# A change to a kernel

A Trainium2 kernel in raw Bass. Each change is traced through the code before it is run; then its result is given, and at the end why.

## The inputs

From the reference program:

~~~python
D_MODEL = 1024
BATCH = 1
SEQ = 512
DEPTH = 1
DEC_BATCH = 8
DEC_SEQ = 4
PAST_LEN = 1024
PAGE_SIZE = 128
NSA_HEADS = 16
NSA_GROUPS = 4
NSA_HPG = NSA_HEADS // NSA_GROUPS
NSA_DK = D_MODEL // NSA_HEADS
CMP_BLOCK = 32
CMP_STRIDE = 16
CMP_HID = 4 * NSA_DK
SEL_BLOCK = 64
N_SEL = 16
WINDOW = 512
FORCE_BONUS = 1e4
N_KV_SLOTS = 4
DIFF_HEADS = 8
DIFF_DD = D_MODEL // (2 * DIFF_HEADS)
DIFF_DV = 2 * DIFF_DD
D_FF = 4 * D_MODEL
NUM_BUCKETS = 32
MAX_DISTANCE = 128
Q_BLOCK = 128
EPS = 1e-6
NEG_INF = -1e30
TINY = 1e-30
SPLIT_SIZES = (NSA_HEADS * NSA_DK, 6 * NSA_GROUPS * NSA_DK, 3 * NSA_HEADS,
               2 * DIFF_HEADS * DIFF_DD, 2 * DIFF_HEADS * DIFF_DD, DIFF_HEADS * DIFF_DV,
               D_MODEL, D_MODEL)
SPLIT_POINTS = tuple(int(v) for v in np.cumsum(SPLIT_SIZES)[:-1])
N_IN = int(sum(SPLIT_SIZES))
kernel_name = "nsa_diffattn_gated_hybrid_step"
~~~

The reference program's inputs, by name, type and shape:

~~~text
x_prompt: float32 [1, 512, 1024]
x_sample: float32 [8, 4, 1024]
cache_nsa_kv: float32 [1, 80, 128, 4, 4, 64]
cache_diff_kv: float32 [1, 80, 128, 2, 8, 128]
cache_nsa_win: float32 [1, 8, 512, 2, 4, 64]
page_table: int32 [8, 8]
rel_bias_table: float32 [32, 24]
attn_norm: float32 [1, 1024]
w_in: float32 [1, 1024, 7728]
nsa_q_gain: float32 [1, 64]
nsa_k_gain: float32 [1, 64]
cmp_pe_k: float32 [1, 32, 64]
cmp_w1_k: float32 [1, 2048, 256]
cmp_w2_k: float32 [1, 256, 64]
cmp_pe_v: float32 [1, 32, 64]
cmp_w1_v: float32 [1, 2048, 256]
cmp_w2_v: float32 [1, 256, 64]
diff_q_gain: float32 [1, 64]
diff_k_gain: float32 [1, 64]
lambda_q1: float32 [1, 64]
lambda_k1: float32 [1, 64]
lambda_q2: float32 [1, 64]
lambda_k2: float32 [1, 64]
diff_subln: float32 [1, 128]
w_o: float32 [1, 1024, 1024]
mlp_norm: float32 [1, 1024]
w_up: float32 [1, 1024, 4096]
w_down: float32 [1, 4096, 1024]
~~~

## The kernel

This version passes the check below. Parts that the changes do not touch are left out, as marked.

~~~python
import math
from contextlib import ExitStack
import numpy as np
import concourse.bass as bass
from concourse import mybir
from concourse.alu_op_type import AluOpType as ALU
F32 = mybir.dt.float32
F32R = mybir.dt.float32r
I32 = mybir.dt.int32
ACT = mybir.ActivationFunctionType
AX = mybir.AxisListType
P = 128
D_MODEL = 1024
SEQ = 512
DEC_B, DEC_T = 8, 4
N_DEC = DEC_B * DEC_T
TOKENS = SEQ + N_DEC
PAST = 1024
PAGE = 128
N_PAGES = PAST // PAGE
HEADS, GROUPS, DK = 16, 4, 64
HPG = HEADS // GROUPS
KVW = GROUPS * DK
CMP_BLOCK, CMP_STRIDE, CMP_HID = 32, 16, 256
SEL_BLOCK = 64
# ... lines 26 to 35 left out
KT = D_MODEL // P
QT = SEQ // P
TT = QT + 1
CW = 512
# ... lines 40 to 43 left out
class Chain:
    def __init__(self, eng, sem, base=0):
        self.eng, self.sem, self.base, self.n = eng, sem, base, 0
    def __call__(self, ins):
        self.n += 1
        ins.then_inc(self.sem, 1)
        self.eng.wait_ge(self.sem, self.base + self.n)
class Space:
# ... lines 52 to 54 left out
    def sb(self, name, shape, dt=F32):
        return self.ctx.enter_context(self.nc.sbuf_tensor(f"{self.stage}_{name}", shape, dt))
    def ps(self, name, shape):
        return self.ctx.enter_context(self.nc.psum_tensor(f"{self.stage}_{name}", shape, F32))
    def sem(self, name):
        self.sems.append(self.nc.alloc_semaphore(f"{self.stage}_{name}"))
        return self.sems[-1]
# ... lines 62 to 65 left out
    return bass.AP(tensor=ap.tensor, offset=ap.offset, ap=[[0, n]] + [list(x) for x in ap.ap][-1:])
Q_N, KV_N, G_N = 0, 1024, 2560
Q_D, K_D, V_D, GA, GB = 2608, 3632, 4656, 5680, 6704
CHUNKS = (
# ... lines 70 to 77 left out
NC = len(CHUNKS)
def project(nc, d):
    with ExitStack() as ctx:
        s = Space(nc, ctx, "pj")
        x = s.sb("x", [P, TT, D_MODEL])
        xh = s.sb("xh", [P, KT, SEQ], F32R)
        xl = s.sb("xl", [P, KT, SEQ], F32R)
        xf = s.sb("xf", [P, 2, CW])
        xsam = s.sb("xsam", [P, KT, N_DEC])
        ident = s.sb("ident", [P, P])
# ... lines 88 to 97 left out
        sq = s.sb("sq", [P, 2, CW])
        stat = s.sb("stat", [P, 2, 3, 8])
# ... lines 100 to 103 left out
        ps = s.ps("ps", [P, TT, CW])
        pt = s.ps("pt", [P, 2, CW])
        ssum_set = s.sem("ssum_set")
        gains_in, table_in, heads_in = s.sem("gains_in"), s.sem("table_in"), s.sem("heads_in")
        x_in = [s.sem(f"x_in{t}") for t in range(TT)]
        x_sq, x_rstd, x_scaled = s.sem("x_sq"), s.sem("x_rstd"), s.sem("x_scaled")
        x_turned, x_copied, x_hi, x_ready = s.sem("x_turned"), s.sem("x_copied"), s.sem("x_hi"), s.sem("x_ready")
# ... lines 111 to 117 left out
        squared, summed, rooted = s.sem("squared"), s.sem("summed"), s.sem("rooted")
        y_ready = s.sem("y_ready")
        stored = [s.sem(f"stored{k}") for k in range(3)]
        dve_step, act_step = s.sem("dve_step"), s.sem("act_step")
        block = ctx.enter_context(nc.Block())
        rows = lambda t: P if t < QT else N_DEC
        units = [(c, t) for c in range(NC + 1) for t in (QT, *range(QT))]
        def dests(c, t):
            name, at = (CHUNKS[c][2], CHUNKS[c][3]) if c < NC else ("g", 0)
# ... lines 127 to 144 left out
        def _(sp):
# ... lines 146 to 167 left out
            for n, (c, t) in enumerate(units):
                if t == QT and c + 2 < NC:
                    sp.wait_ge(tile_done, TT * c + 1)
                    at = CHUNKS[c + 2][0]
# ... lines 172 to 185 left out
        def _(act):
# ... lines 187 to 213 left out
            for n, (c, t) in enumerate(units):
# ... lines 215 to 227 left out
                if kind == "gate":
                    act.wait_ge(tile_done, n + 1)
                    if n >= 3:
                        act.wait_ge(stored[n % 3], store_level[n - 3])
# ... lines 232 to 236 left out
        def _(dve):
            step = Chain(dve, dve_step)
            for t in range(TT):
                nc.vector.nop().then_inc(bank_free[t], 1)
            nc.vector.nop().then_inc(w_split, 1)
# ... lines 242 to 258 left out
            for k in range(KT):
                if k + 1 < KT:
                    gained(k + 1)
                dve.wait_ge(x_hi, k + 1)
                nc.vector.tensor_tensor(xl[:, k, :], xf[:, k % 2, :], xh[:, k, :].bitcast(F32),
                                        ALU.subtract).then_inc(x_ready, 1)
# ... lines 265 to 269 left out
            for j in range(4):
                dve.wait_ge(bias_mm, j + 1)
                nc.vector.tensor_copy(brow[:, 389 * j:389 * (j + 1)], ps[0:24, j, 0:389]).then_inc(bias_row, 1)
            def split(c):
                dve.wait_ge(w_hi, c + 1 if c >= 2 else 1)
                nc.vector.tensor_tensor(wl[:, c % 2, :, :], w[:, c % 2, :, :], wh[:, c % 2, :, :].bitcast(F32),
                                        ALU.subtract).then_inc(w_split, 1)
            split(1)
            dve.wait_ge(w_hi, 2)
            nc.vector.tensor_tensor(wgl[:], wg[:], wgh[:].bitcast(F32), ALU.subtract).then_inc(gates_split, 1)
# ... lines 280 to 283 left out
            for n, (c, t) in enumerate(units):
# ... lines 285 to 287 left out
                if kind != "gate":
                    dve.wait_ge(tile_done, n + 1)
                    if n >= 3:
                        dve.wait_ge(stored[k], store_level[n - 3])
                if kind in ("query", "key", "key_value"):
# ... lines 293 to 295 left out
                    dve.wait_ge(squared, n_sq + 1)
                    nc.vector.tensor_reduce(stat[0:a, m, 0, 0:g], sq[0:a, m, 0:b].rearrange("p (g e) -> p g e", e=DK),
                                            AX.X, ALU.add).then_inc(summed, 1)
                    dve.wait_ge(summed, 2 * n_sq + 1)
                    nc.vector.tensor_scalar(stat[0:a, m, 0, 0:g], stat[0:a, m, 0, 0:g], 1.0 / DK, EPS,
                                            ALU.mult, ALU.add).then_inc(summed, 1)
                    if kind == "key_value":
                        raw = (slice(0, P), slice(KVW, CW)) if t < QT else (slice(64, P), slice(0, P))
                        nc.vector.tensor_copy(y[raw[0], k, raw[1]], ps[raw[0], t, raw[1]]).then_inc(dve_step, 1)
                        step.n += 1
                    dve.wait_ge(rooted, n_sq + 1)
                    step(nc.vector.reciprocal(stat[0:a, m, 2, 0:g], stat[0:a, m, 1, 0:g]))
                    row = {"q": 0, "qd": 1, "diff": 2, "nsa": 3, "win": 3}[CHUNKS[c][2]]
# ... lines 309 to 316 left out
                elif kind == "plain":
                    nc.vector.tensor_copy(y[:, k, 0:cols], ps[:, t, 0:cols]).then_inc(bank_free[t], 1)
# ... lines 319 to 321 left out
        def _(pool):
            pool.wait_ge(first_hi, 1)
            nc.gpsimd.tensor_tensor(wl[:, 0, :, :], w[:, 0, :, :], wh[:, 0, :, :].bitcast(F32), ALU.subtract).then_inc(first_split, 1)
        @block.tensor
        def _(pe):
            pe.wait_ge(table_in, 32)
            pe.wait_ge(mask_row, 1)
            for j in range(4):
                pe.matmul(ps[0:24, j, 0:389], tab[:], hot[:, 389 * j:389 * (j + 1)], start=True, stop=True).then_inc(bias_mm, 1)
            pe.wait_ge(gains_in, 16 * 2)
            pe.wait_ge(x_scaled, TT)
            for k in range(KT):
                if k >= 2:
                    pe.wait_ge(x_copied, k - 1)
                for t in range(QT):
                    ins = pe.transpose(pt[:, k % 2, P * t:P * (t + 1)], x[:, t, P * k:P * (k + 1)], ident[:])
                ins.then_inc(x_turned, 1)
            pe.wait_ge(x_copied, KT)
            for k in range(KT):
                ins = pe.transpose(pt[:, 0, N_DEC * k:N_DEC * (k + 1)], x[0:N_DEC, QT, P * k:P * (k + 1)],
                                   ident[0:N_DEC, 0:N_DEC])
# ... lines 343 to 345 left out
            def chunk(u, c, width, hi, lo, raw):
                pe.wait_ge(bank_free[QT], c + 1)
                for k in range(KT):
                    for j in range(4 if width == CW else 1):
                        n = P if width == CW else width
                        ins = pe.matmul(ps[32 * j:32 * j + 32, QT, 0:n], xsam[:, k, :], raw(k)[:, n * j:n * (j + 1)],
                                        start=k == 0, stop=k == KT - 1)
                ins.then_inc(tile_done, 1)
                for t in range(QT):
                    pe.wait_ge(bank_free[t], c + 1)
                    for k in range(KT):
                        xk = slice(P * t, P * (t + 1))
                        pe.matmul(ps[:, t, 0:width], xh[:, k, xk], hi(k), start=k == 0, stop=False)
                        pe.matmul(ps[:, t, 0:width], xh[:, k, xk], lo(k), start=False, stop=False)
                        ins = pe.matmul(ps[:, t, 0:width], xl[:, k, xk], hi(k), start=False, stop=k == KT - 1)
# ... lines 361 to 364 left out
            with pe.Fori(0, NC // 2) as i:
                for u in range(2):
                    pe.wait_ge(w_split, 2 * i + u + 1)
                    full(u, 2 * i + u)
            pe.wait_ge(w_split, NC)
            full(0, NC - 1)
            pe.wait_ge(gates_split, 1)
            chunk(0, NC, 48, lambda k: wgh[:, k, :], lambda k: wgl[:, k, :], lambda k: wg[:, k, :])
def bucket_of(dist):
    exact = BUCKETS // 2
    if dist < exact:
        return dist
    return min(exact + int(math.log(dist / exact) / math.log(MAX_DIST / exact) * (BUCKETS - exact)), BUCKETS - 1)
def bucket_hot():
    hot = np.zeros((BUCKETS + 1, BROW), np.float32)
    for i in range(BROW):
        dist = BTOP - i
        hot[BUCKETS if dist < 0 else bucket_of(dist), i] = 1.0
    return hot
CH = 64
# ... lines 385 to 636 stand in the diff
def lambda_steps(nc, dve, act_exp_done, lam, lv, step, ready):
    for j in range(2):
        step(nc.vector.tensor_tensor(lv[:, j, :], lv[:, 2 * j, :] if j == 0 else lv[:, 2, :],
                                     lv[:, 1, :] if j == 0 else lv[:, 3, :], ALU.mult))
    nc.vector.tensor_reduce(lam[:, 1:3], lv[:, 0:2, :], AX.X, ALU.add).then_inc(ready, 1)
    dve.wait_ge(act_exp_done, 1)
    step(nc.vector.tensor_tensor(lam[:, 0:1], lam[:, 2:3], lam[:, 1:2], ALU.subtract))
    step(nc.vector.tensor_scalar(lam[:, 0:1], lam[:, 0:1], -LAM_INIT, None, ALU.add))
def prompt_attention(nc, d):
    with ExitStack() as ctx:
        s = Space(nc, ctx, "pa")
        q = s.sb("q", [P, 2, QT, HPG * DK])
        ks = s.sb("ks", [P, 2, QT, 2, DK])
        kw = s.sb("kw", [P, 2, QT, 2, DK])
        kc = s.sb("kc", [CHP, 2, 2, DK])
        vs = s.sb("vs", [P, 2, QT, DK])
        vw = s.sb("vw", [P, 2, QT, DK])
        vc = s.sb("vc", [CHP, 2, DK])
        strip = s.sb("strip", [P, 2, HPG, STRIP])
# ... lines 656 to 663 left out
        kc_t = s.sb("kc_t", [P, CHP])
# ... lines 665 to 675 left out
        ident = s.sb("ident", [P, P])
# ... lines 677 to 679 left out
        ps_s = s.ps("ps_s", [P, 4, CW])
        ps_t = s.ps("ps_t", [P, 2, CW])
        ps_o = s.ps("ps_o", [P, 2, CW])
        consts_in, begun, begun_keys = s.sem("consts_in"), s.sem("begun"), s.sem("begun_keys")
# ... lines 684 to 686 left out
        scores_mm, scored, probs, turned, values_mm = (
            s.sem(n) for n in ("scores_mm", "scored", "probs", "turned", "values_mm"))
        p_copied = [s.sem(f"p_copied{k}") for k in range(2)]
        combined, step_sem, lam_dot, lam_exp = s.sem("combined"), s.sem("dve_step"), s.sem("lam_dot"), s.sem("lam_exp")
# ... lines 691 to 696 left out
        NU, NM = HP * QT * 3, HP * QT
        N_BASE, M_BASE = DHEADS * DU, DHEADS * DM
        G_LOADS, H_LOADS = 12, 4
        class Unit:
            def __init__(self, lhs, rhs, bias, width, values, out, clamp, m, br, nbr):
                self.lhs, self.rhs, self.bias, self.width, self.values, self.out = lhs, rhs, bias, width, values, out
                self.clamp, self.m, self.br, self.nbr = clamp, m, br, nbr
        HALF = [slice(DK * x, DK * (x + 1)) for x in range(2)]
        def group_units(u, m0):
            out = []
            for hp in range(HP):
                for t in range(QT):
# ... lines 709 to 711 left out
                    first = P * (QT - 1 - t)
# ... lines 713 to 730 left out
        def _(sp):
            sp.dma_start(ident[:], d["ident"]).then_inc(consts_in, 16)
            for j, name in enumerate(("lambda_q1", "lambda_k1", "lambda_q2", "lambda_k2")):
                sp.dma_start(lv[:, j, :], spread(d[name], P)).then_inc(consts_in, 16)
            sp.dma_start(gain[:], spread(d["diff_subln"], P)).then_inc(consts_in, 16)
            def tok(ap):
                return ap.rearrange("(t p) c -> p t c", p=P)
            def load_group(g, u):
# ... lines 739 to 747 left out
                for dst, src in pairs:
                    sp.dma_start(dst, src).then_inc(g_in[u], 16)
            def load_head(h, u):
                cols = lambda slot: bass.ds(h * P + slot * 1024, P)
                for dst, src in ((dq[:, u, :, :], tok(d["qd"][0:SEQ, cols(0)])), (dk[:, u, :, :], tok(d["diff_p"][:, cols(0)])),
                                 (dv[:, u, :, :], tok(d["diff_p"][:, cols(1)])),
                                 (dstrip[:, u, :], d["toep"][bass.ds(h + HEADS, 1), :, 0:SEQ].rearrange("h p x -> (h p) x"))):
                    sp.dma_start(dst, src).then_inc(h_in[u], 16)
# ... lines 756 to 774 left out
        def _(pool):
# ... lines 776 to 778 left out
            step = Chain(pool, pool_step)
# ... lines 780 to 788 left out
            nc.gpsimd.nop().then_inc(o_sq, 1)
            pool.wait_ge(window_kept, 16)
        @block.tensor
        def _(pe):
# ... lines 793 to 824 left out
            def turn(x, j, n):
                for a in range(2):
                    pe.wait_ge(probs, 2 * n + a + 1)
                    pe.wait_ge(p_copied[a], n + 1)
                    for k, v in enumerate(x.values):
                        r = v.shape[0]
                        ins = pe.transpose(ps_t[0:r, a, P * k:P * (k + 1)], sc[:, j % 4, a, P * k:P * k + r], ident[:])
                    ins.then_inc(turned, 1)
# ... lines 833 to 842 left out
            def run(units, n0, m0, setup):
                for j in range(len(units) + 3):
                    setup(j)
                    if j < len(units):
                        scores(units[j], j, n0 + j)
                    if 2 <= j < len(units) + 2:
                        turn(units[j - 2], j - 2, n0 + (j - 2))
                    if j >= 3:
                        values(units[j - 3], j - 3, n0 + (j - 3), m0)
# ... lines 852 to 865 left out
        def _(act):
            act.wait_ge(lam_dot, 1)
            nc.scalar.activation(lam[:, 1:3], lam[:, 1:3], ACT.Exp).then_inc(lam_exp, 1)
            def exps(x, j, n):
                for a in range(2):
                    act.wait_ge(scored, 2 * n + a + 5)
                    nc.scalar.activation(sc[:, j % 4, a, 0:x.width], sc[:, j % 4, a, 0:x.width], ACT.Exp, scale=-1.0,
                                         bias=nmax[:, j % 4, a:a + 1], accum_out=rsum[:, x.m % 8, a, x.br:x.br + 1]
# ... lines 874 to 879 left out
            def run(units, n0, setup):
                for j in range(len(units) + 2):
                    setup(j)
                    if j < len(units):
                        exps(units[j], j, n0 + j)
                    if j >= 2:
                        copy(units[j - 2], j - 2, n0 + (j - 2))
# ... lines 887 to 902 left out
        def _(dve):
# ... lines 904 to 910 left out
            step = Chain(dve, step_sem)
# ... lines 912 to 956 left out
            def run(units, n0, setup, scale, combine):
                LAG = 4
                for j in range(len(units) + LAG):
                    setup(j)
                    if j < len(units):
                        score(units[j], j, n0 + j)
                    if 2 <= j < len(units) + 2:
                        copy(units[j - 2], j - 2, n0 + (j - 2))
                    if 3 <= j < len(units) + 3 and units[j - 3].br == units[j - 3].nbr - 1:
                        scale(units[j - 3], n0 + (j - 3))
                    if j >= LAG:
                        x = units[j - LAG]
                        if x.br == x.nbr - 1:
                            combine(x, n0 + (j - LAG))
# ... lines 971 to 993 left out
            step = Chain(dve, step_sem, done)
# ... lines 995 to 1001 left out
ROWS = P // 2
NCOL = PAST + DEC_T
CMPS = ROWS
# ... lines 1005 to 1019 left out
        half, dh = (r // 32) % 2, (r % 32) // DEC_T
# ... lines 1021 to 1029 left out
def decode_attention(nc, d):
    with ExitStack() as ctx:
# ... lines 1032 to 1064 left out
        pg = s.sb("pg", [CMPS, P])
# ... lines 1066 to 1069 left out
        table = s.sb("table", [1, DEC_B * N_PAGES], I32)
        ident = s.sb("ident", [P, P])
# ... lines 1072 to 1079 left out
        consts_in, table_in, b_ready, begun, begun_pe = (
            s.sem(n) for n in ("consts_in", "table_in", "b_ready", "begun", "begun_pe"))
# ... lines 1082 to 1088 left out
        turned, scores_mm, scored = s.sem("turned"), s.sem("scores_mm"), s.sem("scored")
# ... lines 1090 to 1096 left out
        step_sem, lam_dot, lam_exp = s.sem("dve_step"), s.sem("lam_dot"), s.sem("lam_exp")
# ... lines 1098 to 1102 left out
        N = len(STEPS)
        assert N % 3 == 0
        EVEN, ODD = (N + 1) // 2, N // 2
        AT = {x: k for k, x in reversed(list(enumerate(STEPS)))}
# ... lines 1107 to 1113 left out
        TURN_CREDIT = N
# ... lines 1115 to 1135 left out
        def _(sp):
# ... lines 1137 to 1153 left out
            with sp.Fori(0, PAIRS) as i:
                def page(b, k):
# ... lines 1156 to 1183 left out
                def load_k(k):
                    first = N * i + AT["dif", k - 2, 3] + 1 + TURN_CREDIT if k >= 2 else N * i + AT["dif", k + 6, 3] + 1
# ... lines 1186 to 1201 left out
        def _(pool):
            with pool.Fori(0, PAIRS) as i:
# ... lines 1204 to 1210 left out
                for b in range(2):
                    for half in range(2):
                        at = ROWS * b + 32 * half + 16 * half
# ... lines 1214 to 1222 left out
        def _(pe):
# ... lines 1224 to 1226 left out
            def turn(i, j):
# ... lines 1228 to 1277 left out
            def multiply(i, j):
# ... lines 1279 to 1282 left out
                if kind in ("sel", "win", "sel_n", "win_n", "cmp", "dif", "dif_n"):
                    bank, at = score_place(kind, k)
# ... lines 1285 to 1528 left out
def finish(nc, d):
    with ExitStack() as ctx:
# ... lines 1531 to 1545 left out
        ident = s.sb("ident", [P, P])
# ... lines 1547 to 1549 left out
        ps = s.ps("ps", [P, 8, CW])
        h_in, consts_in = s.sem("h_in"), s.sem("consts_in")
# ... lines 1552 to 1554 left out
        merged, turned, t_hi, t_lo = s.sem("merged"), s.sem("turned"), s.sem("t_hi"), s.sem("t_lo")
# ... lines 1556 to 1560 left out
        step_sem, zeroed, y_zeroed, second_part = (s.sem(n) for n in ("dve_step", "zeroed", "y_zeroed", "second_part"))
        block = ctx.enter_context(nc.Block())
        rows = lambda t: P if t < QT else N_DEC
        units = [(t, k) for t in range(TT) for k in range(2)]
        NO = 4
        NU = HALF // 256
# ... lines 1567 to 1579 left out
            def load(n):
                if n >= 2:
                    sp.wait_ge(w_split, n - 1)
                src, k = piece(n)
                sp.dma_start(w[:, n % 2, :].rearrange("p (k c) -> p k c", k=k), src).then_inc(w_in[n % 2], 16)
# ... lines 1585 to 1627 left out
            def high_parts(u):
                t, k = units[u % len(units)]
                act.wait_ge(turned, u + 1)
                nc.scalar.activation(th[:, 4 * k:4 * k + 4, P * t:P * t + rows(t)],
                                     ps[:, 6 + u % 2, 0:4 * rows(t)].rearrange("p (k c) -> p k c", k=4),
                                     ACT.Copy).then_inc(t_hi, 1)
# ... lines 1634 to 1678 left out
            def low_parts(u):
                t, k = units[u % len(units)]
                dve.wait_ge(t_hi, u + 1)
                view = (slice(None), slice(4 * k, 4 * k + 4), slice(P * t, P * t + rows(t)))
                nc.vector.tensor_tensor(tl[view], ps[:, 6 + u % 2, 0:4 * rows(t)].rearrange("p (k c) -> p k c", k=4),
                                        th[view].bitcast(F32), ALU.subtract).then_inc(t_lo, 1)
# ... lines 1685 to 1770 left out
            def turn(u):
                t, k = units[u % len(units)]
                pe.wait_ge(merged, u + 1)
                if u >= 2:
                    pe.wait_ge(t_lo, u - 1)
                n = rows(t)
                src = places[u % 4] if u < len(units) else places[u % 2]
                for j in range(4):
                    ins = pe.transpose(ps[:, 6 + u % 2, n * j:n * (j + 1)], src[0:n, 0, P * j:P * (j + 1)],
                                       ident[0:n, 0:n])
                ins.then_inc(turned, 1)
# ... lines 1782 to 1879 left out
    for source, (name, shape) in VIEWS.items():
# ... lines 1881 to 1884 left out
    for name, shape in SCRATCH.items():
        d[name] = nc.dram_tensor(f"scratch_{name}", shape, F32, kind="Internal").ap()
    for name, shape, _ in OUTPUTS:
# ... lines 1888 to 1891 left out
~~~

## The check

Each version is built for the chip and then run in the instruction-level simulator with its race detector on. The run must end, and the outputs must be finite and agree with the reference within bounds. A version can fail by a data race, a semaphore race, a deadlock, NaN or inf, wrong values, a read of memory that it has not written, or a refusal by the build. The simulator fills memory that was never written with NaN and refuses most reads of bytes that still belong to an earlier tile.

## Change 1, to the kernel above

~~~diff
--- before.py
+++ after.py
@@ -385,252 +385,350 @@
 CHP = SEQ // CMP_STRIDE
 JP = CMP_STRIDE // 2
 CHUNKS_PER_PAGE = PAGE // CMP_STRIDE
-XW = GROUPS * P + 2
+PAGES_AT_ONCE = 2 * N_PAGES
+GW = P + PAGES_AT_ONCE
 def compress(nc, d):
     with ExitStack() as ctx:
         s = Space(nc, ctx, "cm")
         raw = s.sb("raw", [P, 2, CMP_STRIDE, 2 * KVW])
-        laid = s.sb("laid", [P, 2, GROUPS, CMP_STRIDE * DK])
-        xh = s.sb("xh", [P, JP, XW], F32R)
-        xl = s.sb("xl", [P, JP, XW], F32R)
+        xh = s.sb("xh", [P, 2, JP // 2, GROUPS, GW], F32R)
+        xl = s.sb("xl", [P, 2, JP // 2, GROUPS, GW], F32R)
+        laid = s.sb("laid", [P, 2, GROUPS, JP * DK])
         w1h = s.sb("w1h", [P, 2, 2 * JP, CMP_HID], F32R)
         w1l = s.sb("w1l", [P, 2, 2 * JP, CMP_HID], F32R)
         w2 = s.sb("w2", [P, 2, 2, DK])
         pe_t = s.sb("pe_t", [P, 2, 2 * JP])
-        pe_row = s.sb("pe_row", [1, 4 * P])
+        pe_rows = s.sb("pe_rows", [P, 4 * P])
         pe_h = s.sb("pe_h", [P, 4])
+        ones = s.sb("ones", [P, P])
         hid = s.sb("hid", [P, 2, 2, CW])
+        hid_p = s.sb("hid_p", [P, 2, CMP_HID])
         ident = s.sb("ident", [P, P])
         gain = s.sb("gain", [P, DK])
         table = s.sb("table", [1, DEC_B * N_PAGES], I32)
         sq = s.sb("sq", [P, KVW])
         stat = s.sb("stat", [P, 3, GROUPS])
         out = s.sb("out", [P, 2, KVW])
-        pt = s.ps("pt", [P, 4, CW])
-        ph = s.ps("ph", [P, 2, CW])
+        pt = s.ps("pt", [P, 2, CW])
+        ph = s.ps("ph", [P, 4, CW])
         pc = s.ps("pc", [P, 2, CW])
-        consts_in, table_in = s.sem("consts_in"), s.sem("table_in")
+        consts_in, pe_in, table_in, filled = s.sem("consts_in"), s.sem("pe_in"), s.sem("table_in"), s.sem("filled")
         w1_in = [s.sem(f"w1_in{k}") for k in range(2)]
-        w1_hi, w1_lo, pe_mm, pe_ready, pads = (s.sem(n) for n in ("w1_hi", "w1_lo", "pe_mm", "pe_ready", "pads"))
+        w1_hi, w1_lo, pe_mm, pe_copied, pe_ready = (s.sem(n) for n in ("w1_hi", "w1_lo", "pe_mm", "pe_copied", "pe_ready"))
+        laid_out = s.sem("laid_out")
         raw_in = [s.sem(f"raw_in{u}") for u in range(2)]
-        laid_out, pe_row_ready = s.sem("laid_out"), s.sem("pe_row_ready")
         turned, x_hi, x_lo = s.sem("turned"), s.sem("x_hi"), s.sem("x_lo")
-        hid_mm, hid_ready, row_mm = s.sem("hid_mm"), s.sem("hid_ready"), s.sem("row_mm")
+        wrapped_hi, wrapped_lo, half_done = s.sem("wrapped_hi"), s.sem("wrapped_lo"), s.sem("half_done")
+        hid_mm, hid_ready, hid_turned, row_mm = s.sem("hid_mm"), s.sem("hid_ready"), s.sem("hid_turned"), s.sem("row_mm")
         squared, summed, rooted, step_sem, out_ready = (
             s.sem(n) for n in ("squared", "summed", "rooted", "dve_step", "out_ready"))
         stored = [s.sem(f"stored{k}") for k in range(2)]
         block = ctx.enter_context(nc.Block())
-        T_UNIT = 2 * GROUPS
-        N_UNITS = DEC_B
+        N_PAIRS = DEC_B // 2
+        N_UNITS = 2 * N_PAIRS
+        HALVES = 2 * N_UNITS
+        BANKS = 4 * HALVES
         w1 = [d[f"cmp_w1_{x}"].rearrange("(k p) n -> p k n", p=P) for x in "kv"]
-        raw_w1 = [laid[:, k, :, :].rearrange("p g c -> p (g c)").rearrange("p (k n) -> p k n", n=CMP_HID) for k in range(2)]
+        raw_w1 = [raw[:, 1, :, :].rearrange("p j e -> p (j e)")[:, 4096 * k:4096 * (k + 1)].rearrange("p (k n) -> p k n", n=CMP_HID)
+                  for k in range(2)]
+        XP = JP * (P + 2)
+        xph, xpl = [[x[:, 0, :, :, :].rearrange("p j g c -> p (j g c)")[:, XP * k:XP * (k + 1)].rearrange("p (j c) -> p j c", j=JP)
+                     for k in range(2)] for x in (xh, xl)]
         nsa_chunks = d["cache_nsa"].rearrange("n (c j) e -> n c j e", j=CMP_STRIDE)
         nsa_p_chunks = d["nsa_p"].rearrange("(c j) e -> c j e", j=CMP_STRIDE)
+        rows_of = lambda n: P if n < N_UNITS else CHP
+        def half_read(v):
+            return (hid_mm, v + 1) if v % 2 else (half_done, v // 2 + 1)
         @block.sync
         def _(sp):
             sp.dma_start(table[:], d["page_table"]).then_inc(table_in, 16)
-            sp.dma_start(ident[:], d["ident"]).then_inc(consts_in, 16)
+            for k in range(2):
+                sp.dma_start(raw_w1[k], w1[k]).then_inc(w1_in[k], 16)
+            with nc.allow_non_contiguous_dma("the position embedding, by contraction row"):
+                for k, x in enumerate("kv"):
+                    sp.dma_start(pe_t[:, k, :], d[f"cmp_pe_{x}"].rearrange("l e -> (l e)").rearrange("(k p) -> p k", p=P)
+                                 ).then_inc(pe_in, 16)
+            sp.dma_start(ident[:], d["ident"]).then_inc(pe_in, 16)
+            sp.wait_ge(table_in, 16)
+            def load(pair):
+                for at in range(4):
+                    for i in range(at, PAGES_AT_ONCE, 4):
+                        page = sp.value_load(table[0:1, PAGES_AT_ONCE * pair + i:PAGES_AT_ONCE * pair + i + 1],
+                                             min_val=0, max_val=d["cache_nsa"].shape[0] - 1)
+                        sp.dma_start(raw[i:P:PAGES_AT_ONCE, pair % 2, :, :],
+                                     nsa_chunks[bass.ds(page, 1), :, :, 0:2 * KVW].rearrange("n c j e -> (n c) j e")
+                                     ).then_inc(raw_in[pair % 2], 16)
+            def store(n):
+                sp.wait_ge(out_ready, n + 1)
+                if n < N_UNITS:
+                    i = PAGES_AT_ONCE * (n // 2)
+                    dst = d["kc_s" if n % 2 == 0 else "vc_s"].rearrange("(i c) e -> c i e", c=CHUNKS_PER_PAGE)
+                    for c in range(CHUNKS_PER_PAGE):
+                        sp.dma_start(dst[c, i:i + PAGES_AT_ONCE, :], out[PAGES_AT_ONCE * c:PAGES_AT_ONCE * (c + 1), n % 2, :]
+                                     ).then_inc(stored[n % 2], 16)
+                else:
+                    sp.dma_start(d["kc_p" if n % 2 == 0 else "vc_p"], out[0:CHP, n % 2, :]).then_inc(stored[n % 2], 16)
+            load(0)
             sp.dma_start(gain[:], spread(d["nsa_k_gain"], P)).then_inc(consts_in, 16)
             for k, x in enumerate("kv"):
                 sp.dma_start(w2[:, k, :, :], d[f"cmp_w2_{x}"].rearrange("(h p) n -> p h n", p=P)).then_inc(consts_in, 16)
-                with nc.allow_non_contiguous_dma("the position embedding, by contraction row"):
-                    sp.dma_start(pe_t[:, k, :], d[f"cmp_pe_{x}"].rearrange("l e -> (l e)").rearrange("(k p) -> p k", p=P)
-                                 ).then_inc(consts_in, 16)
+            sp.wait_ge(w1_lo, 2)
+            sp.wait_ge(pe_mm, 1)
+            load(1)
+            for pair in range(2, N_PAIRS):
+                sp.wait_ge(laid_out, 4 * (pair - 1))
+                load(pair)
+                store(2 * pair - 4)
+                store(2 * pair - 3)
+            sp.wait_ge(laid_out, 4 * (N_PAIRS - 1))
+            sp.dma_start(raw[0:CHP, 0, :, :], nsa_p_chunks[:, :, 0:2 * KVW]).then_inc(raw_in[0], 16)
+            for n in range(N_UNITS - 4, N_UNITS + 2):
+                store(n)
             for k in range(2):
-                sp.dma_start(raw_w1[k], w1[k]).then_inc(w1_in[k], 16)
-            sp.wait_ge(table_in, 16)
-            def store(n, k, kn):
-                sp.wait_ge(out_ready, n + 3)
-                sp.dma_start(d["kc_s" if k == 0 else "vc_s"][bass.ds(kn * P, P), :], out[:, k, :]).then_inc(stored[k], 16)
-            def load(pair, u):
-                if pair >= 2:
-                    sp.wait_ge(laid_out, 2 * (pair - 1))
-                for b in range(2):
-                    for pg in range(N_PAGES):
-                        page = sp.value_load(table[0:1, bass.ds((2 * pair + b) * N_PAGES + pg, 1)],
-                                             min_val=0, max_val=d["cache_nsa"].shape[0] - 1)
-                        at = CH * b + CHUNKS_PER_PAGE * pg
-                        sp.dma_start(raw[at:at + CHUNKS_PER_PAGE, u, :, :],
-                                     nsa_chunks[bass.ds(page, 1), :, :, 0:2 * KVW].rearrange("n c j e -> (n c) j e")).then_inc(raw_in[u], 16)
-            load(0, 0)
-            load(1, 1)
-            for pair in range(DEC_B // 2):
-                for k in range(2):
-                    store(2 * pair + k, k, pair)
-                if pair + 2 < DEC_B // 2:
-                    load(pair + 2, pair % 2)
-                elif pair + 2 == DEC_B // 2:
-                    sp.wait_ge(laid_out, 2 * (pair + 1))
-                    sp.dma_start(raw[0:CHP, 0, :, :], nsa_p_chunks[:, :, 0:2 * KVW]).then_inc(raw_in[0], 16)
-            for k, name in enumerate(("kc_p", "vc_p")):
-                sp.wait_ge(out_ready, N_UNITS + k + 3)
-                sp.dma_start(d[name], out[0:CHP, k, :]).then_inc(stored[k], 16)
-            for k in range(2):
-                sp.wait_ge(stored[k], 16 * (DEC_B // 2 + 2))
-        FILL = 16 * 2 * N_PAGES
-        PROMPT = [(N_UNITS + k, 0, k, CHP) for k in range(2)]
-        def loop_units(i):
-            return [(4 * i + 2 * u + k, u, k, P) for u in range(2) for k in range(2)]
+                sp.wait_ge(stored[k], 16 * (CHUNKS_PER_PAGE * N_PAIRS + 1))
+        STORED = lambda n: 16 * CHUNKS_PER_PAGE * (n // 2)
+        RAW_LEVEL = lambda pair: 16 * PAGES_AT_ONCE * (pair // 2 + 1)
         @block.scalar
         def _(act):
             for k in range(2):
                 act.wait_ge(w1_in[k], 16)
                 nc.scalar.activation(w1h[:, k, :, :], raw_w1[k], ACT.Copy).then_inc(w1_hi, 1)
+            def high_parts(v):
+                if v >= 2:
+                    act.wait_ge(*half_read(v - 2))
+                for g in range(GROUPS):
+                    i = 4 * v + g
+                    act.wait_ge(turned, i + 1)
+                    nc.scalar.activation(xh[:, v % 2, :, g, 0:P], pt[:, i % 2, :].rearrange("p (j c) -> p j c", j=4),
+                                         ACT.Copy).then_inc(x_hi, 1)
+                act.wait_ge(x_hi, 4 * v + 4)
+                nc.scalar.activation(xh[:, v % 2, :, :, P:GW], xh[:, v % 2, :, :, 1:1 + PAGES_AT_ONCE].bitcast(F32),
+                                     ACT.Copy).then_inc(wrapped_hi, 1)
+            def gelu(n):
+                if n >= 2:
+                    act.wait_ge(row_mm, n - 1)
+                for ht in range(2):
+                    act.wait_ge(hid_mm, 2 * n + ht + 1)
+                    nc.scalar.activation(hid[:, n % 2, ht, :], ph[:, 2 * (n % 2) + ht, :], ACT.Gelu_apprx_tanh,
+                                         bias=pe_h[:, 2 * (n % 2) + ht:2 * (n % 2) + ht + 1]).then_inc(hid_ready, 1)
+            def norm(n):
+                r = rows_of(n)
+                act.wait_ge(row_mm, n + 1)
+                if n >= 2:
+                    act.wait_ge(summed, n)
+                nc.scalar.activation(sq[0:r, :], pc[0:r, 0, 0:KVW], ACT.Square).then_inc(squared, 1)
+                act.wait_ge(summed, n + 2)
+                nc.scalar.activation(stat[0:r, 1, :], stat[0:r, 0, :], ACT.Sqrt).then_inc(rooted, 1)
             act.wait_ge(pe_ready, 1)
-            act.wait_ge(pads, 2)
-            def high_parts(n, r, jh):
-                for g in range(GROUPS):
-                    m = GROUPS * jh + g
-                    act.wait_ge(turned, T_UNIT * n + m + 1)
-                    if m == 0:
-                        act.wait_ge(hid_mm, 2 * n + 1)
-                    nc.scalar.activation(xh[:, 4 * jh:4 * jh + 4, r * g:r * (g + 1)],
-                                         pt[:, m % 4, 0:4 * r].rearrange("p (j c) -> p j c", j=4), ACT.Copy).then_inc(x_hi, 1)
-            def gelu(n, k, r):
-                for ht in range(2):
-                    act.wait_ge(hid_mm, 2 * n + ht + 2)
-                    nc.scalar.activation(hid[:, k, ht, 0:4 * r], ph[:, ht, 0:4 * r], ACT.Gelu_apprx_tanh,
-                                         bias=pe_h[:, 2 * k + ht:2 * k + ht + 1]).then_inc(hid_ready, 1)
-            def norm(n, kn, r):
-                act.wait_ge(row_mm, n + 1)
-                nc.scalar.activation(sq[0:r, :], pc[0:r, 0, 0:KVW], ACT.Square).then_inc(squared, 1)
-                act.wait_ge(summed, 2 * kn + 2)
-                nc.scalar.activation(stat[0:r, 1, :], stat[0:r, 0, :], ACT.Sqrt).then_inc(rooted, 1)
-            def run(units, key_no):
-                for n, u, k, r in units:
-                    high_parts(n, r, 0)
-                    if k == 1:
-                        norm(n - 1, key_no(u), r)
-                    high_parts(n, r, 1)
-                    gelu(n, k, r)
-            with act.Fori(0, 2) as i:
-                run(loop_units(i), lambda u: 2 * i + u)
-            run(PROMPT, lambda u: DEC_B // 2)
+            for v in range(HALVES):
+                high_parts(v)
+                if v % 2 == 0 and v:
+                    gelu(v // 2 - 1)
+                if v % 4 == 3:
+                    norm((v - 3) // 2)
+            act.wait_ge(*half_read(HALVES - 2))
+            for k in range(2):
+                for jh in range(2):
+                    i = BANKS + 2 * k + jh
+                    act.wait_ge(turned, i + 1)
+                    nc.scalar.activation(xph[k][:, 4 * jh:4 * jh + 4, 0:P], pt[:, i % 2, :].rearrange("p (j c) -> p j c", j=4),
+                                         ACT.Copy).then_inc(x_hi, 1)
+            gelu(N_UNITS - 1)
+            for k in range(2):
+                act.wait_ge(hid_mm, 2 * N_UNITS + k + 1)
+                nc.scalar.activation(hid_p[:, k, :], ph[:, k, 0:CMP_HID], ACT.Gelu_apprx_tanh).then_inc(hid_ready, 1)
+            norm(N_UNITS)
         @block.vector
         def _(dve):
-            nc.vector.nop().then_inc(x_lo, 1)
-            for k in range(2):
-                nc.vector.nop().then_inc(out_ready, 1)
-                nc.vector.nop().then_inc(stored[k], 16)
-            nc.vector.memset(xh[:, :, GROUPS * P:XW].bitcast(F32), 0.0).then_inc(pads, 1)
-            nc.vector.memset(xl[:, :, GROUPS * P:XW].bitcast(F32), 0.0).then_inc(pads, 1)
+            step = Chain(dve, step_sem)
+            nc.vector.memset(pe_rows[:], 0.0).then_inc(filled, 1)
+            nc.vector.memset(ones[:], 1.0).then_inc(filled, 1)
             for k in range(2):
                 dve.wait_ge(w1_hi, k + 1)
                 nc.vector.tensor_tensor(w1l[:, k, :, :], raw_w1[k], w1h[:, k, :, :].bitcast(F32),
                                         ALU.subtract).then_inc(w1_lo, 1)
             dve.wait_ge(pe_mm, 1)
-            nc.vector.tensor_copy(pe_row[:].rearrange("p (k n) -> p k n", k=2), pc[0:1, :, 0:CMP_HID]).then_inc(pe_row_ready, 1)
+            dve.wait_ge(filled, 2)
+            for x in range(4):
+                nc.vector.tensor_copy(pe_rows[32 * x:32 * x + 1, :].rearrange("p (k n) -> p k n", k=2),
+                                      pc[32 * x:32 * x + 1, :, 0:CMP_HID]).then_inc(pe_copied, 1)
             dve.wait_ge(pe_mm, 2)
             nc.vector.tensor_copy(pe_h[:], ph[:, 0, 0:4]).then_inc(pe_ready, 1)
-            dve.wait_ge(w1_lo, 2)
-            def lay_out(n, u, k, r, level):
-                if k == 0:
-                    dve.wait_ge(raw_in[u], level)
-                nc.vector.tensor_copy(laid[0:r, k, :, :].rearrange("p g (j e) -> p g j e", e=DK),
-                                      raw[0:r, u, :, KVW * k:KVW * (k + 1)].rearrange("p j (g e) -> p g j e", e=DK)
+            def lay_out(v):
+                n, jh = divmod(v, 2)
+                pair, k = divmod(n, 2)
+                r, u = rows_of(n), pair % 2
+                if k == 0 and jh == 0:
+                    dve.wait_ge(raw_in[u], RAW_LEVEL(pair) if n < N_UNITS else RAW_LEVEL(N_PAIRS - 2) + 16)
+                if v >= 2:
+                    dve.wait_ge(turned, 4 * (v - 1) if v < HALVES + 2 else BANKS + v - HALVES - 1)
+                nc.vector.tensor_copy(laid[0:r, v % 2, :, :].rearrange("p g (j e) -> p g j e", e=DK),
+                                      raw[0:r, u, JP * jh:JP * (jh + 1), KVW * k:KVW * (k + 1)].rearrange("p j (g e) -> p g j e", e=DK)
                                       ).then_inc(laid_out, 1)
-            def low_parts(n, r, jh):
+            lay_out(0)
+            lay_out(1)
+            def low_parts(v):
+                if v >= 2:
+                    dve.wait_ge(*half_read(v - 2))
                 for g in range(GROUPS):
-                    m = GROUPS * jh + g
-                    dve.wait_ge(x_hi, T_UNIT * n + m + 1)
-                    view = (slice(None), slice(4 * jh, 4 * jh + 4), slice(r * g, r * (g + 1)))
-                    nc.vector.tensor_tensor(xl[view], pt[:, m % 4, 0:4 * r].rearrange("p (j c) -> p j c", j=4),
-                                            xh[view].bitcast(F32), ALU.subtract).then_inc(x_lo, 1)
-            def rows(n, k, kn, r, step):
+                    i = 4 * v + g
+                    dve.wait_ge(x_hi, i + 1)
+                    nc.vector.tensor_tensor(xl[:, v % 2, :, g, 0:P], pt[:, i % 2, :].rearrange("p (j c) -> p j c", j=4),
+                                            xh[:, v % 2, :, g, 0:P].bitcast(F32), ALU.subtract).then_inc(x_lo, 1)
+                dve.wait_ge(x_lo, 4 * v + 4)
+                nc.vector.tensor_copy(xl[:, v % 2, :, :, P:GW], xl[:, v % 2, :, :, 1:1 + PAGES_AT_ONCE].bitcast(F32)
+                                      ).then_inc(wrapped_lo, 1)
+            def rows(n):
+                r, k = rows_of(n), n % 2
                 dve.wait_ge(row_mm, n + 1)
-                dve.wait_ge(stored[k], 16 * kn + 16)
-                if k == 1:
+                if n >= 2:
+                    dve.wait_ge(stored[k], STORED(n))
+                if k:
                     nc.vector.tensor_copy(out[0:r, 1, :], pc[0:r, 1, 0:KVW]).then_inc(out_ready, 1)
                     return
-                dve.wait_ge(squared, kn + 1)
+                dve.wait_ge(squared, n // 2 + 1)
                 nc.vector.tensor_reduce(stat[0:r, 0, :], sq[0:r, :].rearrange("p (g e) -> p g e", e=DK),
                                         AX.X, ALU.add).then_inc(summed, 1)
-                dve.wait_ge(summed, 2 * kn + 1)
+                dve.wait_ge(summed, n + 1)
                 nc.vector.tensor_scalar(stat[0:r, 0, :], stat[0:r, 0, :], 1.0 / DK, EPS, ALU.mult, ALU.add).then_inc(summed, 1)
-                dve.wait_ge(rooted, kn + 1)
+                dve.wait_ge(rooted, n // 2 + 1)
                 step(nc.vector.reciprocal(stat[0:r, 2, :], stat[0:r, 1, :]))
                 view = out[0:r, 0, :].rearrange("p (g e) -> p g e", e=DK)
                 step(nc.vector.tensor_tensor(view, pc[0:r, 0, 0:KVW].rearrange("p (g e) -> p g e", e=DK),
                                              stat[0:r, 2, :].unsqueeze(2).to_broadcast([r, GROUPS, DK]), ALU.mult))
                 nc.vector.tensor_tensor(view, view, gain[0:r, :].unsqueeze(1).to_broadcast([r, GROUPS, DK]),
                                         ALU.mult).then_inc(out_ready, 1)
-            def run(units, key_no, step, level):
-                for j, (n, u, k, r) in enumerate(units):
-                    lay_out(n, u, k, r, level)
-                    low_parts(n, r, 0)
-                    if j:
-                        rows(n - 1, 1 - k, kn, r, step)
-                    kn = key_no(u)
-                    low_parts(n, r, 1)
-                rows(n, k, kn, r, step)
-            dve.wait_ge(consts_in, 16 * 6)
-            with dve.Fori(0, 2) as i:
-                run(loop_units(i), lambda u: 2 * i + u, Chain(dve, step_sem, 4 * i), FILL * i + FILL)
-            run(PROMPT, lambda u: DEC_B // 2, Chain(dve, step_sem, 8), 2 * FILL + 16)
+            dve.wait_ge(consts_in, 16 * 3)
+            for v in range(HALVES):
+                low_parts(v)
+                if v % 2 == 1 and v >= 3:
+                    rows((v - 3) // 2)
+                lay_out(v + 2)
+            dve.wait_ge(*half_read(HALVES - 2))
+            for k in range(2):
+                for jh in range(2):
+                    i = BANKS + 2 * k + jh
+                    view = (slice(None), slice(4 * jh, 4 * jh + 4), slice(0, P))
+                    dve.wait_ge(x_hi, i + 1)
+                    nc.vector.tensor_tensor(xpl[k][view], pt[:, i % 2, :].rearrange("p (j c) -> p j c", j=4),
+                                            xph[k][view].bitcast(F32), ALU.subtract).then_inc(x_lo, 1)
+                    if k == 0:
+                        lay_out(HALVES + 2 + jh)
+            rows(N_UNITS - 1)
+            for k in range(2):
+                i = BANKS + 4 + k
+                dve.wait_ge(turned, i + 1)
+                dve.wait_ge(row_mm, N_UNITS - 1 + k)
+                nc.vector.tensor_copy(hid[:, k, :, 0:P], pt[:, i % 2, 0:CMP_HID].rearrange("p (h c) -> p h c", h=2)
+                                      ).then_inc(hid_turned, 1)
+            rows(N_UNITS)
+            rows(N_UNITS + 1)
         @block.tensor
         def _(pe):
-            pe.nop().then_inc(hid_mm, 1)
-            pe.wait_ge(consts_in, 16 * 6)
+            pe.wait_ge(pe_in, 16 * 3)
             for k in range(2):
                 pe.wait_ge(w1_in[k], 16)
-                for kt in range(2 * JP):
-                    ins = pe.matmul(pc[0:1, k, 0:CMP_HID], pe_t[:, k, kt:kt + 1], raw_w1[k][:, kt, :],
-                                    start=kt == 0, stop=kt == 2 * JP - 1)
+                for y in range(JP // 2):
+                    for x in range(4):
+                        kt = 4 * y + x
+                        ins = pe.matmul(pc[32 * x:32 * x + 1, k, 0:CMP_HID], pe_t[:, k, kt:kt + 1], raw_w1[k][:, kt, :],
+                                        start=y == 0, stop=y == JP // 2 - 1)
             ins.then_inc(pe_mm, 1)
-            pe.wait_ge(pe_row_ready, 1)
+            pe.wait_ge(pe_copied, 4)
             for x in range(4):
-                ins = pe.matmul(ph[:, 0, x:x + 1], pe_row[0:1, P * x:P * (x + 1)], ident[0:1, 0:1], start=True, stop=True)
+                ins = pe.matmul(ph[:, 0, x:x + 1], pe_rows[:, P * x:P * (x + 1)], ones[:, 0:1], start=True, stop=True)
             ins.then_inc(pe_mm, 1)
-            pe.wait_ge(pe_ready, 1)
-            pe.wait_ge(w1_lo, 2)
-            def turn(n, u, k, r, jh):
-                for g in range(GROUPS):
-                    m = GROUPS * jh + g
-                    if jh:
-                        pe.wait_ge(x_lo, T_UNIT * n + m - 4 + 2)
-                    for j in range(4):
-                        jp = 4 * jh + j
-                        ins = pe.transpose(pt[:, m % 4, r * j:r * (j + 1)],
-                                           laid[0:r, k, g, P * jp:P * (jp + 1)],
-                                           ident[0:r, 0:r])
-                    ins.then_inc(turned, 1)
-            def hidden(n, k, r):
-                for ht in range(2):
-                    col = slice(P * ht, P * (ht + 1))
-                    for jp in range(JP):
-                        if ht == 0 and jp % 4 == 0:
-                            pe.wait_ge(x_lo, T_UNIT * n + GROUPS * (jp // 4 + 1) + 1)
-                        for half in range(2):
-                            mh, ml = xh[:, jp, half:half + 4 * r], xl[:, jp, half:half + 4 * r]
-                            kt = JP * half + jp
-                            o = ph[:, ht, 0:4 * r]
-                            pe.matmul(o, w1h[:, k, kt, col], mh, start=jp == 0 and half == 0, stop=False)
-                            pe.matmul(o, w1h[:, k, kt, col], ml, start=False, stop=False)
-                            ins = pe.matmul(o, w1l[:, k, kt, col], mh, start=False, stop=jp == JP - 1 and half == 1)
-                    ins.then_inc(hid_mm, 1)
-            def second(n, k, r):
-                pe.wait_ge(hid_ready, 2 * n + 2)
-                pe.wait_ge(out_ready, n + 1)
+            def turn(v, g):
+                if g == 0:
+                    pe.wait_ge(laid_out, v + 1)
+                i = 4 * v + g
+                if i >= 2:
+                    pe.wait_ge(x_lo, i - 1)
+                for j in range(4):
+                    ins = pe.transpose(pt[:, i % 2, P * j:P * (j + 1)], laid[:, v % 2, g, P * j:P * (j + 1)], ident[:])
+                ins.then_inc(turned, 1)
+            def turn_prompt(k, jh):
+                pe.wait_ge(laid_out, HALVES + 2 * k + jh + 1)
+                i = BANKS + 2 * k + jh
+                pe.wait_ge(x_lo, i - 1)
+                for j in range(4):
+                    for g in range(GROUPS):
+                        at = P * j + CHP * g
+                        ins = pe.transpose(pt[:, i % 2, at:at + CHP], laid[0:CHP, jh, g, P * j:P * (j + 1)],
+                                           ident[0:CHP, 0:CHP])
+                ins.then_inc(turned, 1)
+            def second(n):
+                r, k = rows_of(n), n % 2
+                if n < N_UNITS:
+                    pe.wait_ge(hid_ready, 2 * n + 2)
+                else:
+                    pe.wait_ge(hid_turned, k + 1)
+                if n >= 2:
+                    pe.wait_ge(out_ready, n - 1)
                 for g in range(GROUPS):
                     for ht in range(2):
                         ins = pe.matmul(pc[0:r, k, DK * g:DK * (g + 1)], hid[:, k, ht, r * g:r * (g + 1)], w2[:, k, ht, :],
                                         start=ht == 0, stop=ht == 1)
                 ins.then_inc(row_mm, 1)
-            def run(units):
-                for j, (n, u, k, r) in enumerate(units):
-                    if j == 0:
-                        pe.wait_ge(x_lo, T_UNIT * n + 1)
-                    pe.wait_ge(laid_out, n + 1)
-                    turn(n, u, k, r, 0)
-                    if j:
-                        second(*prev)
-                    turn(n, u, k, r, 1)
-                    hidden(n, k, r)
-                    prev = (n, k, r)
-                second(*prev)
-            with pe.Fori(0, 2) as i:
-                run(loop_units(i))
-            run(PROMPT)
+            for g in range(GROUPS):
+                turn(0, g)
+            pe.wait_ge(w1_lo, 2)
+            pe.wait_ge(pe_ready, 1)
+            pe.wait_ge(consts_in, 16 * 3)
+            for v in range(HALVES):
+                n, jh = divmod(v, 2)
+                k = n % 2
+                pe.wait_ge(wrapped_hi, v + 1)
+                pe.wait_ge(wrapped_lo, v + 1)
+                if jh == 0 and n >= 2:
+                    pe.wait_ge(hid_ready, 2 * (n - 1))
+                for j in range(4):
+                    jp = 4 * jh + j
+                    for ht in range(2):
+                        col = slice(P * ht, P * (ht + 1))
+                        o = ph[:, 2 * (n % 2) + ht, :].rearrange("p (g c) -> p g c", g=GROUPS)
+                        for half in range(2):
+                            at = slice(PAGES_AT_ONCE * half, PAGES_AT_ONCE * half + P)
+                            mh, ml = xh[:, v % 2, j, :, at], xl[:, v % 2, j, :, at]
+                            kt = JP * half + jp
+                            first, last = jp == 0 and half == 0, jp == JP - 1 and half == 1
+                            pe.matmul(o, w1h[:, k, kt, col], mh, start=first, stop=False)
+                            pe.matmul(o, w1h[:, k, kt, col], ml, start=False, stop=False)
+                            ins = pe.matmul(o, w1l[:, k, kt, col], mh, start=False, stop=last)
+                        if jp == JP - 1:
+                            ins.then_inc(hid_mm, 1)
+                    if jp == JP // 2 - 1:
+                        ins.then_inc(half_done, 1)
+                    if v + 1 < HALVES:
+                        turn(v + 1, j)
+                    else:
+                        turn_prompt(j // 2, j % 2)
+                    if jh == 0 and n >= 1 and j == 1:
+                        second(n - 1)
+            def hidden_prompt(k):
+                pe.wait_ge(x_lo, BANKS + 2 * k + 2)
+                o = ph[:, k, 0:CMP_HID]
+                pe.matmul(o, ones[:], pe_rows[:, CMP_HID * k:CMP_HID * (k + 1)], start=True, stop=False)
+                for jp in range(JP):
+                    for half in range(2):
+                        kt = JP * half + jp
+                        ch, cl = xph[k][:, jp, half:half + P], xpl[k][:, jp, half:half + P]
+                        pe.matmul(o, ch, w1h[:, k, kt, :], start=False, stop=False)
+                        pe.matmul(o, ch, w1l[:, k, kt, :], start=False, stop=False)
+                        ins = pe.matmul(o, cl, w1h[:, k, kt, :], start=False, stop=jp == JP - 1 and half == 1)
+                ins.then_inc(hid_mm, 1)
+            pe.wait_ge(hid_ready, 2 * (N_UNITS - 1))
+            hidden_prompt(0)
+            second(N_UNITS - 1)
+            hidden_prompt(1)
+            for k in range(2):
+                pe.wait_ge(hid_ready, 2 * N_UNITS + k + 1)
+                i = BANKS + 4 + k
+                for ht in range(2):
+                    ins = pe.transpose(pt[:, i % 2, P * ht:P * (ht + 1)], hid_p[:, k, P * ht:P * (ht + 1)], ident[:])
+                ins.then_inc(turned, 1)
+            for k in range(2):
+                second(N_UNITS + k)
 CHP = SEQ // CMP_STRIDE
 HEADS_AT_ONCE = 4
 LAM_INIT = 0.8 - 0.6 * math.exp(-0.3 * 0)
~~~

### Trace

1. The diff in order.
   - Constants: `XW` goes; `PAGES_AT_ONCE` = 16 and `GW` = 144 come.
   - SBUF: `xh`/`xl` gain two slots, `laid` holds half a unit, `pe_rows`, `ones`, `hid_p` are new.
   - PSUM: `pt` 2, `ph` 4, `pc` 2 banks.
   - Semaphores: `pe_in`, `filled`, `pe_copied`, `wrapped_hi`, `wrapped_lo`, `half_done`, `hid_turned` are new; `pads` and `pe_row_ready` go.
   - Views: `raw_w1` lies over `raw[:, 1]`, `xph`/`xpl` over slot 0 of `xh`/`xl`.
   - sync: page i goes to partitions `i:P:16`; `store` makes eight DMAs.
   - scalar, vector, tensor: loops unrolled over `HALVES` = 16, then a separate prompt path.

2. Space. `raw` 65536, `xh`+`xl` 36864, `laid` 16384, `w1h`+`w1l` 65536, `hid` 8192, `pe_rows`, `hid_p`, `out` 2048 each, the rest 3776: 202432 bytes. The Trainium skill's SBUF page gives about 208 KiB, 212992. PSUM is exactly 8 banks. `raw_w1` takes 2 × 4096 of 8192 elements; `xph` takes 2 × 1040 of 2304. All fit.

3. Position embedding. Do four column groups in one `pc` bank clear each other? They start at partitions 0, 32, 64, 96 with `start=y == 0`. The Trainium skill's PSUM page makes the cleared region bank × quadrant, so each keeps its sum. `pe_rows` is zeroed, `filled` ≥ 2 is awaited, and rows 32x are copied. PE waits `pe_copied` 4; `pe_rows` against `ones[:, 0:1]` sums the four partials. Column 128x matches `pe_h[:, 2k+ht]`. `ones` is ordered through the same vector wait.

4. Loads. Pair 0 fills `raw[:, 0]`: 16 DMAs, 256, equal to `RAW_LEVEL(0)`. Pair 1 overwrites `raw_w1` after `w1_lo` 2 (itself after `w1_hi`) and `pe_mm` 1, covering all three readers. Pair 2 waits `laid_out` 4, pair 3 waits 8, the prompt 12; each is the last copy of the slot's old pair. The levels are then 512, 512, and 528 = `RAW_LEVEL(2)+16`. Every later load follows a wait for the previous full count. Destinations of one load are disjoint partition sets, stepped in dim 0.

5. Layout. Chunk c of page i is partition 16c+i, so the next chunk is 16 columns on. For c=7 column 128+i must be column i+1, which `1:1 + PAGES_AT_ONCE` supplies. At i=7 and 15 the value belongs to no true block, but is finite; the old code likewise mixed neighbours in a final row. `store` sends partitions 16c..16c+15 to rows 8·page+c, the old row order.

6. First trips. `lay_out(0)` and `(1)` use both slots; `lay_out(2)` waits `turned` 4, all banks of v=0. Bank i%2 is reused after `x_lo` ≥ i-1, the low part of i-2, which itself follows the high part. So ScalarE, VectorE and PE never hold one `pt` bank together. `turn(1, 0)` needs `laid_out` 2, present; `turn(2, 0)` needs 3, made after `low_parts(0)`.

7. Slots of `xh`/`xl`. v waits `half_read(v-2)`: v=2 gives `half_done` 1, v=3 gives `hid_mm` 2, v=15 gives `hid_mm` 14. Each is the last matmul on that slot, and PE completes in order. The wrap copies wait `x_hi`/`x_lo` 4v+4 and PE waits both `wrapped` counts, so columns 128..143 are written before the read. Moving shape is [P, 4, 128], matching `ph` viewed by group.

8. Can act, vector and PE block in the middle? At PE v=2, `second(0)` after j=1 needs `hid_ready` 2; `gelu(0)` comes after `high_parts(2)`, whose transposes ran at PE v=1. `norm(0)` at v=3 needs `row_mm` 1 and `summed` 2; `rows(0)` follows `low_parts(3)`, fed by the preceding `high_parts(3)`. v=7 repeats with `norm(2)` and `summed` 2, then 4. The `second(n-1)` at v=2n needs `out_ready` n-2, produced at vector v=2n-3. No circle appears.

9. Stores. `rows(2)` waits `stored[0]` 128, issued by `store(0)` after load(2). `rows(4)` at v=11 waits 256, from `store(2)` after load(3), which needs only `laid_out` 8. `rows(6)` waits 384: `store(4)` follows the prompt load at `laid_out` 12, made at v=9. Final 528 equals 4·128+16 per parity.

10. Reuse of `ph`, `hid`, `pc`. Unit n starts after `hid_ready` 2(n-1), meaning `gelu(n-2)`. `gelu(n)` waits `row_mm` n-1, meaning `second(n-2)`. `pc` waits `out_ready` n-1, after `rows(n-2)` and, through `rooted`, the scalar Square. `sq` reuse is covered by `summed` ≥ n.

11. Prompt transposes at v=15. i=64..67 need `x_lo` 63..66 and `laid_out` 17..20. Does i=66 circle? `lay_out(18)` needs `turned` 65, and x_lo 65 needs `x_hi` 65; both come from i=64. Scalar and vector wait `half_done` 8 first, so slot 0 is free while PE reads slot 1. `gelu(7)` waits `hid_mm` 16, and scalar reaches it with `turned` 68, which does not depend on that gelu.

12. Unwritten column? `hidden_prompt` with half=1 reads column 128 of each 130-wide row, never written through `xph`. The underlying slot was fully filled at v=14, 0:P plus the wrap, so it holds a finite old number. It affects only output row 127, group 3 chunk 31, which has no following chunk; rows 31, 63, 95 already cross groups.

13. Prompt end. `hidden_prompt(0)` writes `ph` bank 0 after `hid_ready` 14, when `gelu(6)` has read it; bank 1 likewise. Bias is `ones` times `pe_rows`, the summed row for every token. `hid_mm` 17, 18 feed `hid_p`; transposes reach `turned` 69, 70, in banks freed by `x_lo` 68. Vector writes `hid[:, k]` after `row_mm` 7 and 8, the last readers. `second(8)` and `second(9)` wait `hid_turned` and `out_ready` 7 and 8. `norm(8)` uses `summed` 8 then 10, matching two increments per key unit.

14. Legality. Wrap copies read F32 and write F32R, three free dims. Matmul operand pairs are both F32R or both F32. GpSimd has no part here, and no DMA touches PSUM.

15. The riskiest access is the prompt view over slot 0; `half_read(HALVES - 2)` closes reuse and the v=14 writes close the extra column. The strided-partition loads remain a small builder uncertainty. No failure was reached, so the forecast is a pass.

Verdict before the run: it passes the check (chance of passing: 87 in 100).

### Result

The version passed the check. It also gave the right result on a Trainium2 chip.

## Why change 1 passed

A near version failed with a semaphore race:

~~~text
SemaphoreRace: SP (I-2178) increments semaphore 100:cm_consts_in from 48 to 64 and is not ordered after PE (I-3518)'s wait for it >= 48, which can be met by SP (I-1950) (incremented it to 16), SP (I-1951) (incremented it to 32), SP (I-1952) (incremented it to 48) and also by SP (I-1951) (incremented it to 32), SP (I-1952) (incremented it to 48) and this update: on hardware the wait may pass after either.
~~~

From that version to this one:

~~~diff
--- before.py
+++ after.py
@@ -413,5 +413,5 @@
         ph = s.ps("ph", [P, 4, CW])
         pc = s.ps("pc", [P, 2, CW])
-        consts_in, table_in, filled = s.sem("consts_in"), s.sem("table_in"), s.sem("filled")
+        consts_in, pe_in, table_in, filled = s.sem("consts_in"), s.sem("pe_in"), s.sem("table_in"), s.sem("filled")
         w1_in = [s.sem(f"w1_in{k}") for k in range(2)]
         w1_hi, w1_lo, pe_mm, pe_copied, pe_ready = (s.sem(n) for n in ("w1_hi", "w1_lo", "pe_mm", "pe_copied", "pe_ready"))
@@ -448,6 +448,6 @@
                 for k, x in enumerate("kv"):
                     sp.dma_start(pe_t[:, k, :], d[f"cmp_pe_{x}"].rearrange("l e -> (l e)").rearrange("(k p) -> p k", p=P)
-                                 ).then_inc(consts_in, 16)
-            sp.dma_start(ident[:], d["ident"]).then_inc(consts_in, 16)
+                                 ).then_inc(pe_in, 16)
+            sp.dma_start(ident[:], d["ident"]).then_inc(pe_in, 16)
             sp.wait_ge(table_in, 16)
             def load(pair):
@@ -562,5 +562,5 @@
                     dve.wait_ge(raw_in[u], RAW_LEVEL(pair) if n < N_UNITS else RAW_LEVEL(N_PAIRS - 2) + 16)
                 if v >= 2:
-                    dve.wait_ge(turned, 4 * (v - 1) if n < N_UNITS else BANKS + v - HALVES - 1 if v > HALVES + 1 else 4 * (v - 1))
+                    dve.wait_ge(turned, 4 * (v - 1) if v < HALVES + 2 else BANKS + v - HALVES - 1)
                 nc.vector.tensor_copy(laid[0:r, v % 2, :, :].rearrange("p g (j e) -> p g j e", e=DK),
                                       raw[0:r, u, JP * jh:JP * (jh + 1), KVW * k:KVW * (k + 1)].rearrange("p j (g e) -> p g j e", e=DK)
@@ -599,5 +599,5 @@
                 nc.vector.tensor_tensor(view, view, gain[0:r, :].unsqueeze(1).to_broadcast([r, GROUPS, DK]),
                                         ALU.mult).then_inc(out_ready, 1)
-            dve.wait_ge(consts_in, 16 * 6)
+            dve.wait_ge(consts_in, 16 * 3)
             for v in range(HALVES):
                 low_parts(v)
@@ -626,5 +626,5 @@
         @block.tensor
         def _(pe):
-            pe.wait_ge(consts_in, 16 * 3)
+            pe.wait_ge(pe_in, 16 * 3)
             for k in range(2):
                 pe.wait_ge(w1_in[k], 16)
@@ -675,5 +675,5 @@
             pe.wait_ge(w1_lo, 2)
             pe.wait_ge(pe_ready, 1)
-            pe.wait_ge(consts_in, 16 * 6)
+            pe.wait_ge(consts_in, 16 * 3)
             for v in range(HALVES):
                 n, jh = divmod(v, 2)
~~~

The place where this could most easily have broken is the first PE wait, because PE starts on the position embedding without waiting for all the constants. `pe.wait_ge(pe_in, 16 * 3)` is safe: only the two `pe_t` loads and the `ident` load increment `pe_in`, so 48 is its final total. `gain` and the two `w2` loads are the only users of `consts_in`. Vector and PE both wait for its total with `consts_in, 16 * 3`.

In the near version all six loads counted on `consts_in`. PE waited for 48 while SP could already issue a fourth load. The message names I-1950 to I-1952 taking the semaphore to 16, 32 and 48. I-2178 takes it from 48 to 64 and is not ordered after PE's wait I-3518. I-2178 is likely the `gain` load, issued after `load(0)`.

The rule comes from the message and the Trainium skill's DMA page. A DMA's 16 increments arrive engine by engine and DMAs finish in no fixed order. A partial wait can therefore pass on the increments of a later load that is ordered neither after the wait nor after the increments it counts, while `pe_t` or `ident` is still landing. PE could then read stale operands on a chip; no chip result is given for the near version.

The trace in hindsight. The forecast was right. But none decided the point that the near version shows. Step 1 lists `pe_in` as new, and no later step counts its three loads, the three left on `consts_in`, or the waits for 48. Step 4 does this kind of count, for `raw_in` only. Step 15 calls the prompt view over slot 0 the riskiest access; its closing reasons hold, yet the split semaphore was left unexamined. The pass settles step 15's doubt about the strided-partition loads: they build, and the chip result was right. It also shows that the finite extra column of step 12 does no harm in the check. Step 3's four column groups likewise gave right values.

To carry over. When a change makes one engine start after only some of the loads that count on a DMA semaphore, check that every increment its wait does not count is ordered after that wait or after the increments it counts; otherwise the loads it waits for need a semaphore of their own.
